# A change to a kernel

A Trainium2 kernel in raw Bass. Each change is traced through the code before it is run; then its result is given, and at the end why.

## The inputs

From the reference program:

~~~python
D_MODEL = 2048
BATCH = 1
SEQ = 256
DEPTH = 4
N_MIXERS = 3
ROPE_THETA = 10000.0
EPS = 1e-6
NEG = -1e30
DA_QK_DIM = 128
DA_V_DIM = 2 * DA_QK_DIM
DA_HEADS = D_MODEL // DA_V_DIM
DA_WIDTH = DA_HEADS * DA_V_DIM
DA_QBLOCK = 128
DA_IN = 2 * DA_HEADS * DA_QK_DIM * 2 + DA_WIDTH + DA_WIDTH
SW_HEAD_DIM = 64
SW_Q_HEADS = D_MODEL // SW_HEAD_DIM
SW_KV_HEADS = SW_Q_HEADS // 8
SW_GROUP = SW_Q_HEADS // SW_KV_HEADS
SW_WIDTH = SW_Q_HEADS * SW_HEAD_DIM
WINDOW = 128
SW_IN = SW_WIDTH + 2 * SW_KV_HEADS * SW_HEAD_DIM + SW_WIDTH
ML_HEADS = 8
ML_V_DIM = D_MODEL // ML_HEADS
ML_QK_DIM = ML_V_DIM // 2
ML_WIDTH = ML_HEADS * ML_V_DIM
ML_CHUNK = 64
ML_IN = 2 * ML_HEADS * ML_QK_DIM + ML_WIDTH + ML_WIDTH + 2 * ML_HEADS + ML_WIDTH
N_A = (DEPTH + 2) // 3
N_B = (DEPTH + 1) // 3
N_C = DEPTH // 3
kernel_name = "hybrid_diffattn_swa_sink_mlstm_gated"
_drawn_inputs = setup_inputs
def setup_inputs(seed: int = 0) -> dict:
    key = jax.random.key(seed)
    ks = jax.random.split(key, 16)
    f32 = jnp.float32
    nrm = lambda k, shape, s: jax.random.normal(k, shape, f32) * s
    x = jax.random.normal(ks[0], (BATCH, SEQ, D_MODEL), f32)
    positions = jnp.broadcast_to(jnp.arange(SEQ, dtype=jnp.int32), (BATCH, SEQ))
    norm_g = 1.0 + nrm(ks[1], (DEPTH, D_MODEL), 0.02)
    final_g = 1.0 + nrm(ks[2], (D_MODEL,), 0.02)
    da_w_in = nrm(ks[3], (N_A, D_MODEL, DA_IN), D_MODEL ** -0.5)
    da_w_out = nrm(ks[4], (N_A, DA_WIDTH, D_MODEL), DA_WIDTH ** -0.5)
    da_lambda = nrm(ks[5], (N_A, 4, DA_QK_DIM), 0.1)
    da_subln_g = 1.0 + nrm(ks[6], (N_A, DA_V_DIM), 0.02)
    sw_w_in = nrm(ks[7], (N_B, D_MODEL, SW_IN), D_MODEL ** -0.5)
    sw_w_out = nrm(ks[8], (N_B, SW_WIDTH, D_MODEL), SW_WIDTH ** -0.5)
    sw_sinks = nrm(ks[9], (N_B, SW_Q_HEADS), 0.5)
    ml_w_in = nrm(ks[10], (N_C, D_MODEL, ML_IN), D_MODEL ** -0.5)
    ib = nrm(ks[11], (N_C, ML_HEADS), 0.1)
    fb = 3.0 + nrm(ks[12], (N_C, ML_HEADS), 0.5)
    ml_b_gates = jnp.concatenate([ib, fb], axis=-1)
    ml_w_out = nrm(ks[13], (N_C, ML_WIDTH, D_MODEL), ML_WIDTH ** -0.5)
    ml_norm_g = 1.0 + nrm(ks[14], (N_C, ML_V_DIM), 0.02)
    return {"x": x, "positions": positions, "norm_g": norm_g, "final_g": final_g,
            "da_w_in": da_w_in, "da_w_out": da_w_out, "da_lambda": da_lambda, "da_subln_g": da_subln_g,
            "sw_w_in": sw_w_in, "sw_w_out": sw_w_out, "sw_sinks": sw_sinks,
            "ml_w_in": ml_w_in, "ml_b_gates": ml_b_gates, "ml_w_out": ml_w_out, "ml_norm_g": ml_norm_g}
def setup_inputs(seed=0):
    import zlib
    import numpy as np
    out = dict(_drawn_inputs(seed))
    spreads = {}
    factors = {'final_g': 2.766, 'da_subln_g': 4.482, 'sw_sinks': 5.723, 'ml_norm_g': 8.0}
    for name, (base, spread) in spreads.items():
        noise = np.random.default_rng([zlib.crc32(name.encode()), seed]).standard_normal(out[name].shape)
        drawn = base * np.exp(spread * noise) if base else spread * noise
        out[name] = __import__('jax').numpy.asarray(drawn.astype(out[name].dtype))
    for name, factor in factors.items():
        out[name] = (out[name] * factor).astype(out[name].dtype)
    return out
~~~

## The kernel

This version passes the check below. Parts that the changes do not touch are left out, as marked.

~~~python
import math
from contextlib import ExitStack
import numpy as np
import concourse.bass as bass
from concourse import mybir
P = 128
F32 = mybir.dt.float32
F32R = mybir.dt.float32r
I32 = mybir.dt.int32
ALU = mybir.AluOpType
ACT = mybir.ActivationFunctionType
AX_X = mybir.AxisListType.X
D = 2048
S = 256
T = S // P
KC = D // P
JW = 512
# ... lines 18 to 20 left out
ITERS = 4
# ... lines 22 to 27 left out
HEAD_JOBS = {"da": 0, "sw": 1, "ml": 0}
ITER_JOBS = {"da": 4, "sw": 2, "ml": 4}
ITER_EMPTIED_BY = {"da": ["act", "act", "dve", "dve"], "sw": ["act", "dve"], "ml": ["act", "dve", "act", "dve"]}
OUT_JOBS = D // JW
BLK = 3 * P
OUT_ORDER = ([(0, p) for p in range(6)] + [(1, p) for p in range(6)] + [(0, 6), (0, 7), (1, 6), (1, 7)]
             + [(n, p) for n in (2, 3) for p in range(PAIRS)])
X_SUM, X_TURN, X_SPLIT, X_END = (18, 20, 27, 3), (16, 18, 25, 1), (20, 22, 29, 5), (14, 16, 24, 32)
# ... lines 36 to 44 stand in the diff
COUNTS = {
# ... lines 46 to 53 stand in the diff
    "v_staged":  ((0, 0, 0), (0, 0, 0), (0, 1, 0), (0, 0, 0)),
# ... lines 55 to 62 stand in the diff
    "exp_done":  ((0, 0, 0), (0, 8, 0), (0, 16, 0), (0, 2, 0)),
    "diff_done": ((0, 0, 0), (0, 4, 0), (0, 0, 0), (0, 0, 0)),
    "sink_arg":  ((0, 0, 0), (0, 0, 0), (0, 2, 0), (0, 0, 0)),
# ... lines 66 to 77 left out
        for l, kind in enumerate(kinds):
# ... lines 79 to 88 left out
def in_iter(l, name, i, n):
    head, per, _ = _counts(l, name)
    return i * per + (BASE[name][l] + head + n)
# ... lines 92 to 96 left out
    for kind, _ in LAYERS:
# ... lines 98 to 104 left out
JOB0, LOOP0, OUT0, EMPTIED_BY = _jobs()
NJOBS = len(EMPTIED_BY)
J0_LAST = NJOBS - 1
def emptied(l, j, i=0):
# ... lines 109 to 111 left out
    step = 2 * sum(w == who for w in EMPTIED_BY[LOOP0[l]:LOOP0[l] + per]) if in_loop else 0
    return who, i * step + 2 * sum(w == who for w in EMPTIED_BY[:j + 1])
class Own:
    def __init__(self, eng, sem):
        self.eng, self.sem, self.n, self.more = eng, sem, 0, 0
    def step(self, instruction):
        instruction.then_inc(self.sem, 1)
        self.n += 1
# ... lines 120 to 134 left out
        self.l, self.kind, self.phase, self.i, self.idx = l, LAYERS[l][0], phase, i, idx
# ... lines 136 to 138 left out
    def due(self, when):
        if self.phase == "iter" and when == self.idx:
            return self.i
        if self.phase == "iter" and when == self.idx + self.period and not self.first:
            return self.i - 1
        if self.phase == "out" and when == self.idx + self.period:
            return ITERS - 1
        return None
# ... lines 147 to 151 left out
def walk(eng, l, pair, own=None, who=None):
    kind = LAYERS[l][0]
# ... lines 154 to 170 left out
def build(nc, x, positions, norm_g, final_g, da_w_in, da_w_out, da_lambda, da_subln_g, sw_w_in, sw_w_out,
          sw_sinks, ml_w_in, ml_b_gates, ml_w_out, ml_norm_g, freqs, out):
    ctx = ExitStack()
    with ctx:
        def sb(name, shape, dt=F32):
            return ctx.enter_context(nc.sbuf_tensor(name, shape, dt))
        def sem(name):
            return ctx.enter_context(nc.semaphore(name))
        xres = sb("xres", [P, T, D])
        xt_hi, xt_lo = sb("xt_hi", [P, KC, S], F32R), sb("xt_lo", [P, KC, S], F32R)
        ot_hi, ot_lo = sb("ot_hi", [P, KC, S], F32R), sb("ot_lo", [P, KC, S], F32R)
        raw = sb("raw", [P, RING, JW])
        w_hi, w_lo = sb("w_hi", [P, RING, JW], F32R), sb("w_lo", [P, RING, JW], F32R)
        qs, gs = (sb(n, [P, T, JW]) for n in ("qs", "gs"))
        shared = sb("shared", [P, D])
        ks = shared[:, 0:T * JW].rearrange("p (t n) -> p t n", t=T)
        rope_a, rope_b = shared[:, 2 * JW:3 * JW], shared[:, 3 * JW:4 * JW]
        ang = shared[:, 0:T * 96].rearrange("p (t n) -> p t n", t=T)
        turns_flat, red_flat = (shared[:, 512 * n:512 * n + 2 * T * 96] for n in (1, 2))
        turns, red = (a.rearrange("p (a t n) -> p a t n", a=2, t=T) for a in (turns_flat, red_flat))
        wide = shared[:].rearrange("p (h n) -> p h n", h=8)
# ... lines 192 to 198 stand in the diff
        ident, ones = sb("ident", [P, P]), sb("ones", [P, P])
        tri = sb("tri", [P, P])
# ... lines 201 to 208 left out
        cos_b, sin_b = sb("cos_b", [P, T, 32]), sb("sin_b", [P, T, 2, 32])
        pos_i, pos_f = sb("pos_i", [P, T], I32), sb("pos_f", [P, T])
# ... lines 211 to 217 stand in the diff
        x_ss, x_sum, x_ms = sb("x_ss", [P, T, 5]), sb("x_sum", [P, T]), sb("x_ms", [P, T])
        rstd, rstd_half = sb("rstd", [P, T]), sb("rstd_half", [P, T])
# ... lines 220 to 233 left out
        with ExitStack() as place:
            qT, kT = (place.enter_context(nc.sbuf_tensor(n, [P, 4, S], F32)) for n in ("qT", "kT"))
            v_all = place.enter_context(nc.sbuf_tensor("v_all", [P, T * 2 * VW], F32))
        with ExitStack() as place:
            q_split = place.enter_context(nc.sbuf_tensor("q_split", [P, 8, S], F32R))
            k_hi, k_lo = (place.enter_context(nc.sbuf_tensor(n, [P, S], F32R)) for n in ("k_hi", "k_lo"))
        picks, m_split = sb("picks", [P, 8, P], F32R), sb("m_split", [P, S], F32R)
        fold = sb("fold", [32, 16])
# ... lines 242 to 247 stand in the diff
        def q_turned(b, a):
            return tp[b][64 * a:64 * a + 64, :].rearrange("p (c n) -> p c n", c=2)
        vs_row, gs_row = (a[0:8].rearrange("p t n -> p (t n)") for a in (vs, gs))
# ... lines 251 to 253 left out
        gate_rows = th[0:32, 0, 0:S]
        def bank(name):
            return ctx.enter_context(nc.psum_tensor(name, [P, 512], F32))
        acc = [[bank(f"acc{b}{t}") for t in range(T)] for b in range(2)]
        tp = [bank(f"tp{b}") for b in range(2)]
        sc = [bank(f"sc{b}") for b in range(2)]
# ... lines 260 to 266 left out
        full = {n: sem(n + "_full") for n in ("tp_0", "tp_1", "sc_0", "sc_1")}
        free = {n: sem(n + "_free") for n in ("tp_0", "tp_1", "sc_0", "sc_1")}
        sig = {n: sem(n) for n in COUNTS if n not in full}
# ... lines 270 to 281 left out
        def wait_emptied(eng, l, j, i=0):
            who, value = emptied(l, j, i)
            eng.wait_ge(act_emptied if who == "act" else dve_emptied, value)
# ... lines 285 to 289 left out
        def _(sp):
# ... lines 291 to 343 left out
            for l, (kind, n) in enumerate(LAYERS):
                w_in = {"da": da_w_in, "sw": sw_w_in, "ml": ml_w_in}[kind][n]
                w_out = {"da": da_w_out, "sw": sw_w_out, "ml": ml_w_out}[kind][n]
                def iteration(i):
                    J = LOOP0[l] + ITER_JOBS[kind] * i
# ... lines 349 to 433 left out
        def _(act):
# ... lines 435 to 489 left out
            def evac(l, J, i, b, dst, heads=None):
                act.wait_ge(pairs_done, PAIRS * (J + 1))
                act.wait_ge(rstd_ready, 2 * l + 2)
                for t in range(T):
# ... lines 494 to 496 left out
                    act.activation(dst[:, t], src, ACT.Copy, scale=rstd[:, t:t + 1]).then_inc(act_emptied, 1)
            def v_evac(l, J, i, b, dst, heads=None):
                act.wait_ge(pairs_done, PAIRS * (J + 1))
                act.wait_ge(rstd_ready, 2 * l + 2)
                for t in range(T):
# ... lines 502 to 504 left out
                    act.activation(dst[:, t], src, ACT.Copy, scale=rstd[:, t:t + 1]).then_inc(sig["v_hi"], 1)
# ... lines 506 to 510 left out
            def take(dst, name, b_ap, index):
                act.wait_ge(full[name], index + 1)
                act.activation(dst, b_ap, ACT.Copy).then_inc(free[name], 1)
# ... lines 514 to 520 left out
            def squares(l, i, h, scale=None):
                ml = LAYERS[l][0] == "ml"
                act.wait_ge(full[f"sc_{h}"], in_iter(l, f"sc_{h}", i, 2 if ml else 3))
                if ml:
                    act.wait_ge(full[f"tp_{h}"], in_iter(l, f"tp_{h}", i, 2))
# ... lines 526 to 532 left out
            def o_turned_hi(l, i, b, index):
                turned_hi(lambda c: ot_hi[:, bass.ds(4 * i + c, 1), :].rearrange("p a n -> p (a n)"), b, f"tp_{b}",
                          index, [scale_col(l, 0), scale_col(l, 1)])
            def side_da(w, l):
# ... lines 537 to 552 left out
                for h in range(2):
                    if (i := w.due(DA["p_copy"][h])) is not None:
                        act.wait_ge(full[f"tp_{h}"], in_iter(l, f"tp_{h}", i, 3))
                        act.activation(p_hi[:, h, :], tp[h][:, 0:BLK], ACT.Copy).then_inc(sig["p_hi"], 1)
# ... lines 557 to 559 left out
                if (i := w.due(DA["g_tanh"])) is not None:
                    tanh_half(l, job(i, 3), i, 1 - par, th)
                if (i := w.due(DA["o_split"])) is not None:
                    for b in range(2):
                        o_turned_hi(l, i, b, in_iter(l, f"tp_{b}", i, 3))
            def side_sw(w, l):
# ... lines 566 to 571 stand in the diff
                    act.wait_ge(full["sc_1"], in_iter(l, "sc_1", i, 1))
                    act.activation(k_hi[:], sc[1][:, 0:S], ACT.Copy).then_inc(sig["split_hi"], 1)
                if (i := w.due(SW["q_copy"])) is not None:
                    for b in range(2):
                        act.wait_ge(full[f"tp_{b}"], in_iter(l, f"tp_{b}", i, 1))
                        for a in range(2):
                            act.activation(q_part(True, b, a), q_turned(b, a), ACT.Copy).then_inc(sig["split_hi"], 1)
# ... lines 579 to 597 stand in the diff
                    return LOOP0[l] + 4 * i + j
                par = LOOP0[l] % 2
                if w.phase == "iter" and w.first:
                    if w.idx in (6, 7):
                        if w.idx == 7:
                            act.wait_ge(picks_ready, 1)
                        part = slice(0, P) if w.idx == 6 else slice(32, 40)
                        one = ident[part, part.start:part.start + 8]
# ... lines 606 to 612 left out
                    if w.idx == 17:
                        act.wait_ge(full["tp_1"], in_head(l, "tp_1", 3))
                        act.activation(exp_nm[:], tp[1][:, 0:16].rearrange("p (t h) -> p t h", t=T), ACT.Exp, scale=-1.0)\
                           .then_inc(free["tp_1"], 1)
# ... lines 617 to 628 left out
                for h in range(2):
                    if (i := w.due(ML["weigh"][h])) is not None:
                        act.wait_ge(sig["p_whole"], in_iter(l, "p_whole", i, h + 1))
                        act.activation(p_hi[:, h, :], scr[:, 2 + h, :], ACT.Copy).then_inc(sig["p_hi"], 1)
# ... lines 633 to 649 left out
            def pair(w, j0, i, j, p):
                J = j0 + ITER_JOBS[w.kind] * i
# ... lines 652 to 666 left out
                act.activation(w_hi[:, q:q + 2, :], raw[:, q:q + 2, :], ACT.Copy).then_inc(hi_ready, 1)
# ... lines 668 to 674 left out
            for t in range(T):
                act.wait_ge(rstd_ready, 2 * NL + t + 1)
                for n in (1, 2):
                    part = xres[:, t, JW * n:JW * n + JW]
# ... lines 679 to 682 left out
        def _(pe):
            def fill_wait(name, index):
                if not isinstance(index, int) or index > 0:
                    pe.wait_ge(free[name], index)
            def turn(dst, src, last=None):
                n = src.shape[0]
                m = pe.transpose(dst, src, ident[0:n, 0:n])
                if last is not None:
                    m.then_inc(full[last], 1)
            def turn_four(src, index, b):
                fill_wait(f"tp_{b}", index)
# ... lines 694 to 721 left out
            def mixed(h, index):
                name = f"sc_{h}"
                fill_wait(name, index)
                va, vb = ((da_v_hi[:, t, S * h:S * h + S], da_v_lo[:, t, S * h:S * h + S]) for t in range(T))
                _, last = weighted(sc[h][:, 0:S], sc[h][:, S:2 * S], h, va, vb)
                last.then_inc(full[name], 1)
            def side_da(w, l):
# ... lines 729 to 734 left out
                for m in range(4):
                    if (i := w.due(DA["score"] + m)) is not None:
# ... lines 737 to 739 left out
                        fill_wait(name, in_iter(l, name, i, m // 2))
                        pe.matmul(s[:, 0:P], qT[:, m, 0:P], kT[:, m, 0:P], start=True, stop=True)
                        pe.matmul(s[:, P:BLK], qT[:, m, P:S], kT[:, m, :], start=True, stop=True).then_inc(full[name], 1)
                for h in range(2):
                    if (i := w.due(DA["p_T"][h])) is not None:
                        pe.wait_ge(sig["diff_done"], in_iter(l, "diff_done", i, 2 * h + 2))
                        fill_wait(f"tp_{h}", in_iter(l, f"tp_{h}", i, 2))
                        for c in range(3):
                            turn(tp[h][:, P * c:P * c + P], scr[:, 2 * h, P * c:P * c + P], f"tp_{h}" if c == 2 else None)
                    if (i := w.due(DA["pv"][h])) is not None:
                        pe.wait_ge(free[f"tp_{h}"], in_iter(l, f"tp_{h}", i, 3))
                        wait_emptied(pe, l, LOOP0[l] + 2, i)
                        mixed(h, in_iter(l, f"sc_{h}", i, 2))
                if (i := w.due(DA["o_T"])) is not None:
                    for b in range(2):
                        pe.wait_ge(free[f"sc_{b}"], in_iter(l, f"sc_{b}", i, 3))
                    turn_eight(lambda t: gs[:, t, :], [in_iter(l, f"tp_{b}", i, 3) for b in range(2)])
            def side_sw(w, l):
                if (i := w.due(SW["k_T"])) is not None:
                    pe.wait_ge(sig["k_staged"], in_iter(l, "k_staged", i, 1))
                    fill_wait("sc_1", in_iter(l, "sc_1", i, 0))
                    for t in range(T):
                        turn(sc[1][:, P * t:P * t + P], k_stage[:, t, :, :].rearrange("p a n -> p (a n)"),
                             "sc_1" if t == 1 else None)
# ... lines 764 to 782 stand in the diff
                        if h == 0:
                            pe.wait_ge(free["sc_1"], in_iter(l, "sc_1", i, 1))
# ... lines 785 to 788 left out
                        fill_wait("sc_0", in_iter(l, "sc_0", i, h))
                        q = q_split[:, h, :]
                        pe.matmul(sc[0][:, 0:P], q[:, 0:P], k_hi[:, 0:P], start=True, stop=False)
                        pe.matmul(sc[0][:, 0:P], q[:, 0:P], k_lo[:, 0:P], start=False, stop=True)
                        pe.matmul(sc[0][:, P:BLK], q[:, P:S], k_hi[:], start=True, stop=False)
                        pe.matmul(sc[0][:, P:BLK], q[:, P:S], k_lo[:], start=False, stop=True).then_inc(full["sc_0"], 1)
                for h in range(8):
                    if (i := w.due(SW["p_T"] + h)) is not None:
                        b = h % 2
                        pe.wait_ge(sig["exp_done"], in_iter(l, "exp_done", i, 2 * h + 2))
                        fill_wait(f"tp_{b}", in_iter(l, f"tp_{b}", i, 1 + h // 2))
# ... lines 800 to 807 stand in the diff
                                turn(tp[b][:, S * c + P * t:S * c + P * t + P],
                                     gs[:, t, P * (2 * b + c):P * (2 * b + c) + P], f"tp_{b}" if c + t == 2 else None)
            def gates(w, l):
                if w.idx == 2:
                    for b in range(2):
                        pe.wait_ge(free[f"tp_{b}"], in_head(l, f"tp_{b}", 0))
                    for k in range(KC):
                        pe.matmul(tp[0][0:32, 0:S], wg_both[:, k, :], xt_hi[:, k, :], start=k == 0, stop=False)
                        m = pe.matmul(tp[0][0:32, 0:S], wg_both[:, k, :], xt_lo[:, k, :], start=False, stop=k == KC - 1)
                    m.then_inc(full["tp_0"], 1)
                if w.idx == 4:
                    pe.wait_ge(free["tp_0"], in_head(l, "tp_0", 1))
                    for t in range(T):
                        m = pe.matmul(tp[1][:, 16 * t:16 * t + 16], gate_rows[:, P * t:P * t + P], fold[:], start=True, stop=True)
                    m.then_inc(full["tp_1"], 1)
                if w.idx == 7:
# ... lines 824 to 826 left out
                    pe.matmul(tp[1][:, 16:24], ones[:], lf[:, 0, :], start=True, stop=True).then_inc(full["tp_1"], 1)
# ... lines 828 to 835 left out
                for n in range(4):
                    if w.idx == 13 + n // 2 * 2:
# ... lines 838 to 841 left out
                        fill_wait(f"sc_{b}", in_head(l, f"sc_{b}", n // 2))
                        for c in range(2):
                            m = pe.matmul(sc[b][:, S * c:S * c + S], picks[:, 2 * n + c, :], m_split[:], start=True, stop=True)
                        m.then_inc(full[f"sc_{b}"], 1)
            def side_ml(w, l):
                if w.phase == "iter" and w.first:
                    gates(w, l)
                if (i := w.due(ML["qk_T"])) is not None:
                    wait_emptied(pe, l, LOOP0[l], i)
                    turn_eight(lambda t: qs[:, t, :], [in_iter(l, f"tp_{b}", i, 0) for b in range(2)])
                for h in range(2):
                    if (i := w.due(ML["score"][h])) is not None:
                        for b in range(2):
                            pe.wait_ge(free[f"tp_{b}"], in_iter(l, f"tp_{b}", i, 1))
                        fill_wait(f"sc_{h}", in_iter(l, f"sc_{h}", i, 0))
                        pe.matmul(sc[h][:, 0:S], kT[:, h, 0:P], qT[:, h, :], start=True, stop=True)
                        pe.matmul(sc[h][:, S:BLK], kT[:, h, P:S], qT[:, h, P:S], start=True, stop=True)\
                          .then_inc(full[f"sc_{h}"], 1)
                    if (i := w.due(ML["pv"][h])) is not None:
                        wait_emptied(pe, l, LOOP0[l] + 1, i)
                        pe.wait_ge(free[f"sc_{h}"], in_iter(l, f"sc_{h}", i, 1))
                        pe.wait_ge(gate_dve, 7)
                        fill_wait(f"sc_{h}", in_iter(l, f"sc_{h}", i, 1))
                        fill_wait(f"tp_{h}", in_iter(l, f"tp_{h}", i, 1))
                        pe.wait_ge(sig["p_lo"], in_iter(l, "p_lo", i, h + 1))
                        va, vb = ((ml_v_hi[:, t, h, :], ml_v_lo[:, t, h, :]) for t in range(T))
                        first, last = weighted(ml_values(h, 0), ml_values(h, 1), h, va, vb)
                        first.then_inc(full[f"sc_{h}"], 1)
                        last.then_inc(full[f"tp_{h}"], 1)
                if (i := w.due(ML["o_T"])) is not None:
                    for b in range(2):
                        pe.wait_ge(free[f"sc_{b}"], in_iter(l, f"sc_{b}", i, 2))
                    turn_eight(lambda t: gs[:, t, :], [in_iter(l, "tp_0", i, 2), in_iter(l, "tp_1", i, 2)])
            sides = {"da": side_da, "sw": side_sw, "ml": side_ml}
            def inputs_ready(w, j, p):
                if w.start and j == 0:
                    pe.wait_ge(free[f"tp_{p % 2}"], in_out(-1, f"tp_{p % 2}", p // 2 + 1))
# ... lines 879 to 885 stand in the diff
                        pe.wait_ge(free[name], in_out(w.l - 1, name, 3 if p == 0 else 4))
            def pair(w, j0, i, j, p):
                J = j0 + ITER_JOBS[w.kind] * i
                w.first_job_of_layer = j0 == JOB0[w.l] and (w.phase == "head" or w.first)
                pe.wait_ge(lo_ready, PAIRS * J + p + 1)
                slot = 2 * (p % LAG)
                if w.phase == "out":
# ... lines 893 to 905 left out
                hi, lo = (ot_hi, ot_lo) if w.phase == "out" else (xt_hi, xt_lo)
                def chunk(k, t):
# ... lines 908 to 933 left out
                if w.start and w.idx == 5:
                    pe.wait_ge(gains_in, 48)
                    fill_wait("sc_1", 1)
                    pe.transpose(sc[1][:, 0:6], rows[64:70, :], ident[64:70, 64:70]).then_inc(full["sc_1"], 1)
# ... lines 938 to 946 left out
        def _(dve):
# ... lines 948 to 978 left out
            dve.tensor_copy(gcol[:, 0:64], sc[1][:, 0:64]).then_inc(free["sc_1"], 1)
# ... lines 980 to 1006 left out
                    dve.tensor_copy(gcol[:, 64:70], sc[1][:, 0:6]).then_inc(free["sc_1"], 1)
# ... lines 1008 to 1040 left out
            def o_turned_lo(l, i, b, index, nth):
                pick = lambda buf, c: buf[:, bass.ds(4 * i + c, 1), :].rearrange("p a n -> p (a n)")
                turned_lo(lambda c: pick(ot_lo, c), lambda c: pick(ot_hi[:].bitcast(F32), c), b, f"tp_{b}", index,
                          [scale_col(l, 0), scale_col(l, 1)], in_iter(l, "t_hi", i, 2 * nth))
# ... lines 1045 to 1048 left out
            def take(dst, name, b_ap, index):
                dve.wait_ge(full[name], index + 1)
                dve.tensor_copy(dst, b_ap).then_inc(free[name], 1)
# ... lines 1052 to 1083 left out
            def gate(l, J, i, b, base_ap=None):
# ... lines 1085 to 1098 left out
            def mix(l, i, factors):
                wait_emptied(dve, l, LOOP0[l] + 3, i)
                for h in range(2):
                    for t in range(T):
                        part = gs[:, t, S * h:S * h + S]
# ... lines 1104 to 1111 left out
            def v_rest(l, i, b, hi, lo, heads=None):
                for t in range(T):
                    dve.wait_ge(sig["v_hi"], in_iter(l, "v_hi", i, t + 1))
# ... lines 1115 to 1119 left out
            def side_da(w, l):
                n_da = LAYERS[l][1]
                par = LOOP0[l] % 2
                for t in range(T):
                    if (i := w.due(DA["q_evac"] + t)) is not None:
                        wait_emptied(dve, l, LOOP0[l], i)
                        rope(qs, t, 4, 64, cos_a, sin_a, JW, in_iter(l, "roped", i, t))
                    if (i := w.due(DA["k_evac"] + t)) is not None:
                        wait_emptied(dve, l, LOOP0[l] + 1, i)
# ... lines 1129 to 1153 left out
                for h in range(2):
                    if (i := w.due(DA["p_copy"][h])) is not None:
                        dve.wait_ge(full[f"tp_{h}"], in_iter(l, f"tp_{h}", i, 3))
                        dve.wait_ge(sig["p_hi"], in_iter(l, "p_hi", i, h + 1))
                        dve.tensor_tensor(p_lo[:, h, :], tp[h][:, 0:BLK], p_hi[:, h, :].bitcast(F32), ALU.subtract)\
                           .then_inc(free[f"tp_{h}"], 1)
                if (i := w.due(DA["gate"])) is not None:
                    gate(l, LOOP0[l] + 4 * i + 3, i, 1 - par)
                if (i := w.due(DA["mix"])) is not None:
                    dve.wait_ge(sig["o_rstd"], in_iter(l, "o_rstd", i, 2))
                    mix(l, i, o_rs)
                if (i := w.due(DA["o_split"])) is not None:
                    for b in range(2):
# ... lines 1167 to 1172 stand in the diff
                        rope(ks, t, 4, 32, cos_b, sin_b, S, in_head(l, "roped", t))
                    if (i := w.due(SW["q_evac"] + t)) is not None:
                        wait_emptied(dve, l, LOOP0[l], i)
                        rope(qs, t, 8, 32, cos_b, sin_b, JW, in_iter(l, "roped", i, t))
                if (i := w.due(SW["k_stage"])) is not None:
                    dve.wait_ge(sig["roped"], in_head(l, "roped", 2))
# ... lines 1179 to 1186 stand in the diff
                    dve.tensor_tensor(k_lo[:], sc[1][:, 0:S], k_hi[:].bitcast(F32), ALU.subtract).then_inc(free["sc_1"], 1)
                if (i := w.due(SW["q_copy"])) is not None:
                    for b in range(2):
                        dve.wait_ge(full[f"tp_{b}"], in_iter(l, f"tp_{b}", i, 1))
                        for a in range(2):
                            dve.wait_ge(sig["split_hi"], in_iter(l, "split_hi", i, 2 + 2 * b + a))
                            op = dve.tensor_tensor(q_part(False, b, a), q_turned(b, a), q_part(True, b, a).bitcast(F32),
                                                   ALU.subtract)
# ... lines 1195 to 1198 left out
                for g in range(2):
                    four = slice(4 * g, 4 * g + 4)
                    if (i := w.due(SW["den"][g])) is not None:
                        dve.wait_ge(sig["sink_exp"], in_iter(l, "sink_exp", i, g + 1))
                        dve.wait_ge(sig["exp_done"], in_iter(l, "exp_done", i, 8 * g + 8))
# ... lines 1204 to 1235 stand in the diff
                        dve.wait_ge(sig["neg_max"], in_iter(l, "neg_max", i, 4 * g + 4))
                        minus = sink_cur[:, four].unsqueeze(2).to_broadcast([P, 4, T])
                        dve.tensor_tensor(sink_t[:, four, :], neg_max_t[:, four, :], minus, ALU.subtract)\
                           .then_inc(sig["sink_arg"], 1)
                if (i := w.due(SW["gate"])) is not None:
                    gate(l, LOOP0[l] + 2 * i + 1, i, 1 - par)
            def gates(w, l):
# ... lines 1243 to 1245 left out
                if w.idx == 7:
                    dve.wait_ge(full["tp_0"], in_head(l, "tp_0", 1))
                    chain(dve.tensor_tensor(fold[:], ident[0:32, 0:16], ident[0:32, 16:32], ALU.add))
                    dve.tensor_copy(gate_rows, tp[0][0:32, 0:S]).then_inc(free["tp_0"], 1)
                if w.idx == 9:
                    dve.wait_ge(full["tp_1"], in_head(l, "tp_1", 1))
                    dve.wait_ge(rstd_ready, 2 * l + 2)
                    own.step(dve.scalar_tensor_tensor(gz[:, 0, :], tp[1][:, 0:16], rstd[:, 0:1], gbias[:], ALU.mult, ALU.add))
                    dve.scalar_tensor_tensor(gz[:, 1, :], tp[1][:, 16:32], rstd[:, 1:2], gbias[:], ALU.mult, ALU.add)\
                       .then_inc(free["tp_1"], 1)
                    own.wait()
                    dve.wait_ge(free["tp_1"], in_head(l, "tp_1", 1))
                    z = gz[:, :, 8:16]
                    dve.scalar_tensor_tensor(lf_a[:], z, -1.0, z, ALU.mult, ALU.min).then_inc(gate_dve, 1)
                if w.idx == 10:
                    dve.wait_ge(gate_act, 1)
                    dve.tensor_scalar(lf_u[:], lf_e[:], 1.0, None, ALU.add).then_inc(gate_dve, 1)
# ... lines 1263 to 1268 left out
                    dve.scalar_tensor_tensor(lf[:], gz[:, :, 8:16], 0.0, lf[:], ALU.min, ALU.add).then_inc(gate_dve, 1)
                if w.idx == 12:
                    dve.wait_ge(full["tp_1"], in_head(l, "tp_1", 2))
                    dve.tensor_copy(F_t[:].rearrange("p a b -> p (a b)"), tp[1][:, 0:24]).then_inc(free["tp_1"], 1)
                    dve.wait_ge(free["tp_1"], in_head(l, "tp_1", 2))
                    own.step(dve.tensor_tensor(rcol[:, 2, :], gz[:, 1, 0:8], F_t[:, 1, :], ALU.subtract))
                    chain(dve.tensor_tensor(rcol[:, 0, :], gz[:, 0, 0:8], F_t[:, 0, :], ALU.subtract))
                    dve.tensor_tensor(rcol[:, 1, :], rcol[:, 0, :], F_t[:, 2, :], ALU.add).then_inc(gate_dve, 1)
                if w.idx == 14:
                    dve.wait_ge(full["tp_0"], in_head(l, "tp_0", 2))
                    r = tp[0][0:8, :].rearrange("p (a t n) -> p a t n", a=2, t=T)
                    own.step(dve.tensor_copy(run_a[:, :, PAD:PAD + P], r[:, 0]))
                    dve.tensor_copy(F_r[:], r[:, 1]).then_inc(free["tp_0"], 1)
                    dve.wait_ge(free["tp_0"], in_head(l, "tp_0", 2))
                    own.wait()
                for n in range(7):
                    if w.idx == 14 + n // 4:
                        step = 2 ** n
# ... lines 1287 to 1289 left out
                if w.idx == 20:
                    dve.wait_ge(free["sc_1"], in_head(l, "sc_1", 2))
                    own.step(dve.memset(ml_v_hi[:, :, :, S:VW].bitcast(F32), 1.0))
                    dve.memset(ml_v_lo[:, :, :, S:VW].bitcast(F32), 0.0).then_inc(gate_dve, 1)
                if w.idx == 15:
# ... lines 1295 to 1299 left out
                    hi, lo = (m_split[at:at + 8].rearrange("p (t n) -> p t n", t=T) for at in (0, 32))
                    dve.tensor_tensor(m_r[:], top, F_r[:], ALU.add).then_inc(gate_dve, 1)
                    chain(dve.tensor_copy(hi, top))
                    dve.tensor_tensor(lo, top, hi.bitcast(F32), ALU.subtract).then_inc(gate_dve, 1)
# ... lines 1304 to 1367 left out
            def final_gain(n):
                dve.wait_ge(final_in, 16)
                dve.wait_ge(sig["x_sq"], in_out(NL - 1, "x_sq", 2 * n + 2))
                for t in range(T):
                    part = xres[:, t, JW * n:JW * n + JW]
                    dve.tensor_tensor(part, part, shared[:, JW * n:JW * n + JW], ALU.mult).then_inc(y_gained, 1)
            def add_residual(l, n):
                b = (OUT0[l] + n) % 2
                dve.wait_ge(pairs_done, PAIRS * OUT0[l] + X_END[n])
                for t in range(T):
                    part = xres[:, t, JW * n:JW * n + JW]
                    dve.tensor_tensor(part, part, acc[b][t][:], ALU.add).then_inc(dve_emptied, 1)
            def pair(w, j0, i, j, p):
                J = j0 + ITER_JOBS[w.kind] * i
# ... lines 1382 to 1402 left out
            part = xres[:, 1, JW * last:]
            chain(dve.tensor_tensor(part, part, acc[J0_LAST % 2][1][:], ALU.add))
            def add_and_square(t, n):
                cols = slice(JW * last + S * n, JW * last + S * n + S)
                part = xres[:, t, cols]
# ... lines 1408 to 1413 left out
            for t in range(T):
# ... lines 1415 to 1423 left out
                part = xres[:, t, 0:JW]
# ... lines 1425 to 1448 left out
~~~

## The check

Each version is built for the chip and then run in the instruction-level simulator with its race detector on. The run must end, and the outputs must be finite and agree with the reference within bounds. A version can fail by a data race, a semaphore race, a deadlock, NaN or inf, wrong values, a read of memory that it has not written, or a refusal by the build. The simulator fills memory that was never written with NaN and refuses most reads of bytes that still belong to an earlier tile.

## Change 1, to the kernel above

~~~diff
--- before.py
+++ after.py
@@ -36,9 +36,10 @@
 DA = dict(q_evac=11, q_T=10, q_copy=14, k_evac=19, k_T=18, k_copy=22, v_evac=27,
           score=20, softmax=24, diff=(26, 28), p_T=(24, 26), p_copy=(28, 30), pv=(26, 28), ssq=(30, 32),
           g_tanh=35, gate=36, mix=37, o_T=35, o_split=39)
-SW = dict(kv_evac=3, k_stage=10, v_stage=12, k_T=10, k_copy=14, q_evac=11, q_T=11, q_copy=15,
-          score=12, softmax=16, p_T=14, p_copy=18, pv=16, sink=(20, 24), den=(22, 26),
-          g_tanh=19, gate=20, mix=(23, 27), o_T=(21, 25), o_split=(25, 29))
+SW = dict(kv_evac=3, k_stage=10, v_stage=14, k_T=10, k_copy=14, q_evac=11, q_T=11, q_copy=15,
+          score=12, softmax=16, p_T=14, p_copy=18, pv=(17, 19, 21, 23), o_sum=(22, 24, 26, 28),
+          sink=(20, 24), den=(22, 25), g_tanh=19, gate=20, g_scale=(23, 26), g_T=(21, 24),
+          o_gate=(25, 28), o_hi=(26, 29), o_lo=(27, 30))
 ML = dict(qk_evac=11, qk_T=15, qk_copy=19, score=(17, 18), decay=(18, 19), weigh=(21, 22),
           v_evac=19, pv=(20, 21), den=25, ssq=26, comb=29, o_tanh=27,
           g_tanh=35, gate=36, mix=37, o_T=35, o_split=39)
@@ -46,8 +47,8 @@
     "tp_0":      ((0, 0, 4), (0, 4, 4), (0, 6, 4), (2, 3, 4)),
     "tp_1":      ((0, 0, 4), (0, 4, 4), (0, 6, 4), (3, 3, 4)),
     "sc_0":      ((0, 0, 0), (0, 3, 0), (0, 8, 0), (2, 2, 0)),
-    "sc_1":      ((2, 0, 0), (0, 3, 0), (0, 3, 0), (2, 2, 0)),
-    "t_hi":      ((0, 0, 16), (0, 4, 16), (0, 4, 16), (0, 4, 16)),
+    "sc_1":      ((2, 0, 0), (0, 3, 0), (0, 5, 0), (2, 2, 0)),
+    "t_hi":      ((0, 0, 16), (0, 4, 16), (0, 2, 16), (0, 4, 16)),
     "x_sq":      ((0, 0, 8), (0, 0, 8), (0, 0, 8), (0, 0, 8)),
     "roped":     ((0, 0, 0), (0, 4, 0), (2, 2, 0), (0, 0, 0)),
     "k_staged":  ((0, 0, 0), (0, 0, 0), (0, 1, 0), (0, 0, 0)),
@@ -55,8 +56,11 @@
     "split_hi":  ((0, 0, 0), (0, 0, 0), (0, 5, 0), (0, 0, 0)),
     "split_lo":  ((0, 0, 0), (0, 0, 0), (0, 2, 0), (0, 0, 0)),
     "neg_max":   ((0, 0, 0), (0, 4, 0), (0, 8, 0), (0, 0, 0)),
-    "v_hi":      ((0, 0, 0), (0, 2, 0), (0, 0, 0), (0, 2, 0)),
-    "p_hi":      ((0, 0, 0), (0, 2, 0), (0, 0, 0), (0, 2, 0)),
+    "v_hi":      ((0, 0, 0), (0, 2, 0), (0, 1, 0), (0, 2, 0)),
+    "p_hi":      ((0, 0, 0), (0, 2, 0), (0, 8, 0), (0, 2, 0)),
+    "o_rest":    ((0, 0, 0), (0, 0, 0), (0, 4, 0), (0, 0, 0)),
+    "g_scaled":  ((0, 0, 0), (0, 0, 0), (0, 2, 0), (0, 0, 0)),
+    "ot_done":   ((0, 0, 0), (0, 0, 0), (0, 2, 0), (0, 0, 0)),
     "p_whole":   ((0, 0, 0), (0, 0, 0), (0, 0, 0), (0, 2, 0)),
     "p_lo":      ((0, 0, 0), (0, 0, 0), (0, 0, 0), (0, 2, 0)),
     "decay_arg": ((0, 0, 0), (0, 0, 0), (0, 0, 0), (0, 2, 0)),
@@ -192,7 +196,6 @@
         th = sb("th", [P, T, JW])
         scr = sb("scr", [P, 8, BLK])
         scr_flat = scr[:].rearrange("p a b -> p (a b)")
-        pT = sb("pT", [P, 2, BLK])
         p_hi, p_lo = sb("p_hi", [P, 2, BLK], F32R), sb("p_lo", [P, 2, BLK], F32R)
         v_hi, v_lo = (sb(n, [P, T * 2 * (S + 2)], F32R) for n in ("v_hi", "v_lo"))
         junk_o, junk_x = sb("junk_o", [P, S]), sb("junk_x", [P, JW])
@@ -211,7 +214,7 @@
         freq = sb("freq", [P, 96])
         lam_s, lam = sb("lam_s", [P, 2, 2]), sb("lam", [P, 2])
         sinks, sink_cur = sb("sinks", [P, 32]), sb("sink_cur", [P, 8])
-        k_stage, v_stage = sb("k_stage", [P, T, 2, 64]), sb("v_stage", [P, T, 64])
+        k_stage = sb("k_stage", [P, T, 2, 64])
         row_max, neg_max_t = sb("row_max", [P, 8, T]), sb("neg_max_t", [P, 8, T])
         exp_sum, exp_inv = sb("exp_sum", [P, 8, T]), sb("exp_inv", [P, 8, T])
         sink_t = sb("sink_t", [P, 8, T])
@@ -242,6 +245,11 @@
         vs = v_all[:, 0:T * JW].rearrange("p (t n) -> p t n", t=T)
         da_v_hi, da_v_lo = (a[:, 0:T * JW].rearrange("p (t n) -> p t n", t=T) for a in (v_hi, v_lo))
         ml_v_hi, ml_v_lo = (a[:].rearrange("p (t h n) -> p t h n", t=T, h=2) for a in (v_hi, v_lo))
+        sw_p_hi, sw_p_lo = ([own, other[:, 0:2 * BLK].rearrange("p (h n) -> p h n", h=2)]
+                            for own, other in ((p_hi, v_hi), (p_lo, v_lo)))
+        v_both = v_hi[:, 2 * BLK:2 * BLK + 2 * P].rearrange("p (t n) -> p t n", t=T)
+        th_rows = th[:].rearrange("p t (c n) -> p (t c) n", c=2)
+        o_rest = sb("o_rest", [64, 2, S])
         def q_part(hi, b, a):
             at = 64 * (a if hi else 1 - a)
             return q_split[at:at + 64].rearrange("p (b c a) n -> p b a c n", b=2, a=2)[:, b, a]
@@ -566,6 +574,10 @@
                 par = LOOP0[l] % 2
                 if w.phase == "iter" and w.first and w.idx == SW["kv_evac"]:
                     evac(l, JOB0[l], 0, JOB0[l] % 2, ks)
+                if (i := w.due(SW["v_stage"])) is not None:
+                    wait_emptied(act, l, JOB0[l])
+                    act.wait_ge(full["sc_1"], in_iter(l, "sc_1", i, 0))
+                    act.activation(v_both[:, :, 0:64], ks[:, :, bass.ds(64 * i + S, 64)], ACT.Copy).then_inc(sig["v_hi"], 1)
                 if (i := w.due(SW["q_evac"])) is not None:
                     evac(l, LOOP0[l] + 2 * i, i, par, qs)
                 if (i := w.due(SW["k_copy"])) is not None:
@@ -579,19 +591,34 @@
                 for h in range(8):
                     if (i := w.due(SW["softmax"] + h)) is not None:
                         exps(l, i, h, h)
-                    if h % 2 == 0 and (i := w.due(SW["p_copy"] + h)) is not None:
-                        take(pT[:, 0, :], "tp_0", tp[0][:, 0:BLK], in_iter(l, "tp_0", i, 1 + h // 2))
+                    if (i := w.due(SW["p_copy"] + h)) is not None:
+                        b, g = h % 2, h // 2
+                        if b == 0:
+                            act.wait_ge(full["sc_1"], in_iter(l, "sc_1", i, g))
+                        act.wait_ge(full[f"tp_{b}"], in_iter(l, f"tp_{b}", i, 2 + g))
+                        act.activation(sw_p_hi[g % 2][:, b, :], tp[b][:, 0:BLK], ACT.Copy).then_inc(sig["p_hi"], 1)
                 for g in range(2):
                     if (i := w.due(SW["sink"][g])) is not None:
                         act.wait_ge(sig["sink_arg"], in_iter(l, "sink_arg", i, g + 1))
                         part = sink_t[:, 4 * g:4 * g + 4, :]
                         act.activation(part, part, ACT.Exp).then_inc(sig["sink_exp"], 1)
                 if (i := w.due(SW["g_tanh"])) is not None:
+                    if not (isinstance(i, int) and i == 0):
+                        act.wait_ge(sig["ot_done"], in_iter(l, "ot_done", i, 0))
                     tanh_half(l, LOOP0[l] + 2 * i + 1, i, 1 - par, th)
             def side_sw_first(w, l):
+                for g in range(4):
+                    if (i := w.due(SW["o_sum"][g])) is not None:
+                        act.wait_ge(full["sc_1"], in_iter(l, "sc_1", i, 2 + g))
+                        if g or not isinstance(i, int) or i:
+                            act.wait_ge(free["sc_1"], in_iter(l, "sc_1", i, 1 + g))
+                        act.activation(o_rest[:].rearrange("p a n -> p (a n)"), sc[1][64:P, :], ACT.Copy)\
+                           .then_inc(sig["o_rest"], 1)
                 for b in range(2):
-                    if (i := w.due(SW["o_split"][b])) is not None:
-                        o_turned_hi(l, i, b, in_iter(l, f"tp_{b}", i, 5))
+                    if (i := w.due(SW["o_hi"][b])) is not None:
+                        act.wait_ge(free[f"tp_{b}"], in_iter(l, f"tp_{b}", i, 6))
+                        act.activation(ot_hi[:, bass.ds(4 * i + 2 * b, 2), :], th_rows[:, 2 * b:2 * b + 2, :], ACT.Copy)\
+                           .then_inc(sig["t_hi"], 1)
             to_view = scr_flat[:, 4 * BLK:4 * BLK + T * JW].rearrange("p (t n) -> p t n", t=T)
             def side_ml(w, l):
                 def job(i, j):
@@ -764,19 +791,19 @@
                 if (i := w.due(SW["q_T"])) is not None:
                     pe.wait_ge(sig["roped"], in_iter(l, "roped", i, 2))
                     turn_eight(lambda t: qs[:, t, :], [in_iter(l, f"tp_{b}", i, 0) for b in range(2)])
-                for h in range(8):
-                    if (i := w.due(SW["pv"] + h)) is not None:
-                        b, g = h % 2, h // 4
-                        pe.wait_ge(free[f"tp_{b}"], in_iter(l, f"tp_{b}", i, 2 + h // 2))
+                for g in range(4):
+                    if (i := w.due(SW["pv"][g])) is not None:
+                        for b in range(2):
+                            pe.wait_ge(free[f"tp_{b}"], in_iter(l, f"tp_{b}", i, 2 + g))
                         pe.wait_ge(sig["v_staged"], in_iter(l, "v_staged", i, 1))
-                        if h % 4 == 0:
-                            fill_wait("sc_1", in_iter(l, "sc_1", i, 1 + g))
-                        o0, o1 = (sc[1][:, S * t + 64 * (h % 4):S * t + 64 * (h % 4) + 64] for t in range(T))
-                        pe.matmul(o0, pT[:, b, 0:P], v_stage[:, 0, :], start=True, stop=True)
-                        pe.matmul(o1, pT[:, b, P:2 * P], v_stage[:, 0, :], start=True, stop=False)
-                        m = pe.matmul(o1, pT[:, b, 2 * P:BLK], v_stage[:, 1, :], start=False, stop=True)
-                        if h % 4 == 3:
-                            m.then_inc(full["sc_1"], 1)
+                        fill_wait("sc_1", in_iter(l, "sc_1", i, 1 + g))
+                        oT = sc[1][:].rearrange("p (a n) -> p a n", a=2)
+                        hi, lo = sw_p_hi[g % 2], sw_p_lo[g % 2]
+                        pe.matmul(oT, v_both[:, 0, :], hi[:, :, 0:S], start=True, stop=False)
+                        pe.matmul(oT, v_both[:, 0, :], lo[:, :, 0:S], start=False, stop=False)
+                        pe.matmul(oT[:, :, P:S], v_both[:, 1, :], hi[:, :, S:BLK], start=False, stop=False)
+                        pe.matmul(oT[:, :, P:S], v_both[:, 1, :], lo[:, :, S:BLK], start=False, stop=True)\
+                          .then_inc(full["sc_1"], 1)
                 for h in range(8):
                     if (i := w.due(SW["score"] + h)) is not None:
                         b = h // 4
@@ -800,8 +827,8 @@
                         for c in range(3):
                             turn(tp[b][:, P * c:P * c + P], scr[:, h, P * c:P * c + P], f"tp_{b}" if c == 2 else None)
                 for b in range(2):
-                    if (i := w.due(SW["o_T"][b])) is not None:
-                        pe.wait_ge(free["sc_1"], in_iter(l, "sc_1", i, 2 + b))
+                    if (i := w.due(SW["g_T"][b])) is not None:
+                        pe.wait_ge(sig["g_scaled"], in_iter(l, "g_scaled", i, b + 1))
                         fill_wait(f"tp_{b}", in_iter(l, f"tp_{b}", i, 5))
                         for c in range(2):
                             for t in range(T):
@@ -879,7 +906,10 @@
                     return
                 for b in {0: (0, 1), 6: (0,), 7: (1,)}.get(p, ()):
                     name = f"tp_{b}"
-                    if w.phase == "out" and j == 0:
+                    if w.phase == "out" and j == 0 and w.kind == "sw":
+                        pe.wait_ge(sig["ot_done"], in_iter(w.l, "ot_done", ITERS - 2 if p == 0 else ITERS - 1,
+                                                           2 if p == 0 else b + 1))
+                    elif w.phase == "out" and j == 0:
                         uses = _counts(w.l, name)[1]
                         pe.wait_ge(free[name], in_iter(w.l, name, ITERS - 2 if p == 0 else ITERS - 1, uses))
                     if w.first_job_of_layer:
@@ -1167,6 +1197,19 @@
                         o_turned_lo(l, i, b, in_iter(l, f"tp_{b}", i, 3), b)
             def side_sw(w, l):
                 par = LOOP0[l] % 2
+                for g in range(4):
+                    if (i := w.due(SW["o_sum"][g])) is not None:
+                        if g == 0:
+                            wait_emptied(dve, l, LOOP0[l] + 1, i)
+                        dve.wait_ge(full["sc_1"], in_iter(l, "sc_1", i, 2 + g))
+                        dve.wait_ge(sig["o_rest"], in_iter(l, "o_rest", i, g + 1))
+                        for a in range(2):
+                            op = dve.tensor_tensor(th_rows[64 * a:64 * a + 64, g, :], sc[1][0:64, S * a:S * a + S],
+                                                   o_rest[:, a, :], ALU.add)
+                            if a == 0:
+                                own.step(op)
+                            else:
+                                op.then_inc(free["sc_1"], 1)
                 for t in range(T):
                     if w.phase == "iter" and w.first and w.idx == SW["kv_evac"] + 1 + t:
                         wait_emptied(dve, l, JOB0[l])
@@ -1179,8 +1222,10 @@
                     for a in range(2):
                         own.step(dve.tensor_copy(k_stage[:, :, a, :], ks[:, :, bass.ds(64 * i, 64)]))
                     dve.tensor_copy(sink_cur[:], sinks[:, bass.ds(8 * i, 8)]).then_inc(sig["k_staged"], 1)
-                if (i := w.due(SW["v_stage"])) is not None:
-                    dve.tensor_copy(v_stage[:], ks[:, :, bass.ds(64 * i + S, 64)]).then_inc(sig["v_staged"], 1)
+                if (i := w.due(SW["v_stage"] + 1)) is not None:
+                    dve.wait_ge(sig["v_hi"], in_iter(l, "v_hi", i, 1))
+                    dve.tensor_tensor(v_both[:, :, 64:P], ks[:, :, bass.ds(64 * i + S, 64)], v_both[:, :, 0:64].bitcast(F32),
+                                      ALU.subtract).then_inc(sig["v_staged"], 1)
                 if (i := w.due(SW["k_copy"])) is not None:
                     dve.wait_ge(full["sc_1"], in_iter(l, "sc_1", i, 1))
                     dve.wait_ge(sig["split_hi"], in_iter(l, "split_hi", i, 1))
@@ -1204,32 +1249,38 @@
                         chain(dve.tensor_tensor(exp_sum[:, four, :], exp_sum[:, four, :], sink_t[:, four, :], ALU.add))
                         own.step(dve.reciprocal(exp_inv[:, four, :], exp_sum[:, four, :]))
                 for g in range(2):
-                    if (i := w.due(SW["mix"][g])) is not None:
+                    if (i := w.due(SW["g_scale"][g])) is not None:
                         four = slice(4 * g, 4 * g + 4)
                         wait_emptied(dve, l, LOOP0[l] + 1, i)
-                        dve.wait_ge(full["sc_1"], in_iter(l, "sc_1", i, 2 + g))
                         own.wait()
                         for t in range(T):
-                            o = sc[1][:, S * t:S * t + S].rearrange("p (h n) -> p h n", h=4)
-                            tmp = th[:, t, S * g:S * g + S]
+                            part = gs[:, t, S * g:S * g + S].rearrange("p (h n) -> p h n", h=4)
                             inv = exp_inv[:, four, t:t + 1].to_broadcast([P, 4, 64])
-                            own.step(dve.tensor_tensor(tmp.rearrange("p (h n) -> p h n", h=4), o, inv, ALU.mult))
+                            op = dve.tensor_tensor(part, part, inv, ALU.mult)
+                            if t == 1:
+                                op.then_inc(sig["g_scaled"], 1)
+                for b in range(2):
+                    rows_b = th_rows[:, 2 * b:2 * b + 2, :]
+                    if (i := w.due(SW["o_gate"][b])) is not None:
+                        dve.wait_ge(full[f"tp_{b}"], in_iter(l, f"tp_{b}", i, 6))
                         own.wait()
-                        for t in range(T):
-                            part = gs[:, t, S * g:S * g + S]
-                            op = dve.tensor_tensor(part, part, th[:, t, S * g:S * g + S], ALU.mult)
-                            if t == 1:
-                                op.then_inc(free["sc_1"], 1)
-                for b in range(2):
-                    if (i := w.due(SW["o_split"][b])) is not None:
-                        o_turned_lo(l, i, b, in_iter(l, f"tp_{b}", i, 5), b)
+                        dve.tensor_tensor(th[:, b, :], tp[b][:], th[:, b, :], ALU.mult).then_inc(free[f"tp_{b}"], 1)
+                    if (i := w.due(SW["o_lo"][b])) is not None:
+                        dve.wait_ge(sig["t_hi"], in_iter(l, "t_hi", i, b + 1))
+                        chunk = bass.ds(4 * i + 2 * b, 2)
+                        dve.tensor_tensor(ot_lo[:, chunk, :], rows_b, ot_hi[:].bitcast(F32)[:, chunk, :], ALU.subtract)\
+                           .then_inc(sig["ot_done"], 1)
                 for h in range(8):
                     if (i := w.due(SW["softmax"] + h)) is not None:
                         if h == 0:
                             dve.wait_ge(sig["k_staged"], in_iter(l, "k_staged", i, 1))
                         row_maxima(l, i, h, h, 0, in_iter(l, "sc_0", i, h), mask_sw)
-                    if h % 2 and (i := w.due(SW["p_copy"] + h)) is not None:
-                        take(pT[:, 1, :], "tp_1", tp[1][:, 0:BLK], in_iter(l, "tp_1", i, 1 + h // 2))
+                    if (i := w.due(SW["p_copy"] + 1 + h)) is not None:
+                        b, g = h % 2, h // 2
+                        dve.wait_ge(full[f"tp_{b}"], in_iter(l, f"tp_{b}", i, 2 + g))
+                        dve.wait_ge(sig["p_hi"], in_iter(l, "p_hi", i, h + 1))
+                        dve.tensor_tensor(sw_p_lo[g % 2][:, b, :], tp[b][:, 0:BLK], sw_p_hi[g % 2][:, b, :].bitcast(F32),
+                                          ALU.subtract).then_inc(free[f"tp_{b}"], 1)
                 for g in range(2):
                     four = slice(4 * g, 4 * g + 4)
                     if (i := w.due(SW["sink"][g])) is not None:
~~~

### Trace

1. The hunks in order.
 - SW schedule: `v_stage` moves to 14. `pv` becomes (17,19,21,23). `o_sum`, `g_scale`, `g_T`, `o_gate`, `o_hi` and `o_lo` are added. `mix`, `o_T` and `o_split` go.
 - COUNTS: sw `sc_1` 3 to 5, `t_hi` 4 to 2, `v_hi` 1, `p_hi` 8, and new `o_rest`, `g_scaled`, `ot_done`.
 - Buffers: `pT` and `v_stage` are removed. `sw_p_hi`, `sw_p_lo`, `v_both`, `th_rows` and `o_rest` are added.
 - ACT: v high half, `p_copy` for all heads, `ot_done` wait before `g_tanh`, `o_rest` copy, `o_hi`.
 - PE: `pv` produces transposed output in sc_1, `g_T` turns the gate into tp_b, and the layer-end wait uses `ot_done`.
 - DVE: `o_sum`, v low half, `g_scale`, `o_gate`, `o_lo`, `p_copy` low halves at `SW["p_copy"] + 1 + h`.

2. Do the views fit? `v_hi` holds 2*2*258 = 1032 elements. The second p buffer takes 0..767 and `v_both` takes 768..1023. `th_rows` has 4 rows of 256, row g = 2t+c. All are inside their tensors.

3. Are the new operands legal? `oT` is [128, 2, 256] fp32, 2 KiB, one bank. The moving operand `hi[:, :, 0:S]` has 512 columns, the stationary one 128, both F32R. `o_sum` reads one PSUM and one SBUF tensor, both starting at partition 0. `o_gate` reads one PSUM tensor, within the one-PSUM-input limit the Trainium skill's PSUM page gives for VectorE.

4. Is the accumulation right? The first matmul, `start=True`, covers the bank. The next adds all columns, and the last two add only columns P:S of each head. The bits were set by the first, so the sum is v0·P(q, k0) for both query blocks plus v1·P(q1, k1). Rows 0:64 hold the v-high product and 64:128 the v-low product, which `o_sum` adds. Head 2g+a goes to partitions 64a of chunk g, matching the gate's `P * (2 * b + c)` columns.

5. Can `p_copy` overwrite a buffer that pv still reads? sc_1 fills per iteration: `k_T` is 1, pv g is 2+g. ACT at even h waits `full["sc_1"]` at 5i+g. For g=2 that is 5i+2, so pv 0 has finished with buffer 0. For g=3 it is pv 1. For g=0 it is all five fills of the previous iteration. This is covered for the odd head too, since ACT queues it later.

6. Is `v_both` safe? ACT's write waits for `full["sc_1"]` at 5i, hence pv 3 of i-1. DVE waits `v_hi`, and PE waits `v_staged`, which follows both. Closed.

7. Is `o_rest` safe? For g>0 ACT waits `free["sc_1"]` at 5i+1+g, which DVE's `o_sum` g-1 brings. For g=0 and later iterations, 5i+1 includes the k copy after the last `o_sum`. Closed.

8. Does `o_sum` overwrite th before gate has read it? `wait_emptied(dve, l, LOOP0[l] + 1, i)` needs the gate job's DVE evacuation. `g_tanh` of i waits `ot_done` at 2i, so `o_lo` of i-1 is over. Closed.

9. The tp_0 cycle within one iteration. Fills: `q_T` is 1, `p_T` for h=0,2,4,6 gives 2,3,4,5, and `g_T[0]` is 6, matching the count of 6. Frees: `q_copy` 1; `p_copy` low halves h=0,2,4,6 give 2,3,4,5; `o_gate[0]` gives 6. pv's wait of `2 + g` confirms that numbering.

10. Can PE reach `g_T[0]` fill 6? At index 21 it waits `g_scaled` at 1 (DVE index 23), then `fill_wait(f"tp_{b}", in_iter(l, f"tp_{b}", i, 5))`, that is free tp_0 at 6i+5 over the base. Only the low-half subtract of h=6 makes the fifth free. That subtract is due at 18+1+6 = 25 on DVE.

11. What does DVE do at index 25? `o_gate=(25, 28)`, so `o_gate[0]` is due at 25 too. The order of `side_sw` on DVE in the printed code is: `o_sum`, ropes, `k_stage`, v low half, `k_copy`, `q_copy`, `den`, `g_scale`, then `for b in range(2)` with `o_gate` and `o_lo`, then `for h in range(8)` with `softmax` and `p_copy`. Thus `o_gate[0]` is issued before the h=6 subtract.

12. Numbers for i=0, base omitted. Before index 25, frees of tp_0 come from `q_copy` (15), h=0 (19), h=2 (21), h=4 (23): total 4. At 25 DVE runs `dve.wait_ge(full[f"tp_{b}"], in_iter(l, f"tp_{b}", i, 6))`, needing 6. PE has issued five fills: `q_T` and `p_T` at 14, 16, 18, 20. The sixth is `g_T[0]`, held by `free >= 5`. The fifth free stands behind DVE's own wait. The wait on full tp_0 at 6 and the wait on free tp_0 at 5 hold each other.

13. Could another line supply the fifth free? ACT's `p_copy` now increments only `p_hi`; the old `take(pT[:, 0, :], "tp_0", ...)`, which freed tp_0 from ACT without depending on DVE, was removed. `fill_wait` skips only integer indices not above 0. A lookahead of either engine does not help, because both waits sit in order in their own streams. The left-out lines of `walk` cannot split this function, since both blocks lie in one `side_sw` call.

14. For b=1: `o_gate[1]` is at 28, the h=7 subtract at 26, and `g_T[1]` at 24. That order is sound, so only b=0 is caught.

15. Other index distances: pv g on PE at 17+2g waits on DVE at 20+2g, three steps ahead. The ring depth is in left-out lines, so nothing is decided from it. The layer-end `ot_done` waits are reached only later.

16. Weighing: arithmetic, layout and buffer guards trace cleanly up to index 25 of the first sliding-window iteration. There DVE waits for a PE fill that needs a later DVE instruction, on every schedule. The forecast is a deadlock in the second layer, before any wrong value could reach the output.

Verdict before the run: it deadlocks (chance of passing: 3 in 100).

### Result

The version read memory that it had not written, or went out of bounds.

~~~text
RuntimeError: Attempt to read data for sbuf tensor q_split (id: 80) accessed memory that's potentially conflicting with
  - o_rest (line 180, 
~~~

## Trying a fix

The message says that a read of `q_split` meets bytes shared with `o_rest`; it is cut after "line 180," and gives no address. `q_split` is allocated inside `with ExitStack() as place`, which releases its bytes when it closes. The later `picks`, `m_split` and `fold` take 4096 + 1024 + 64 = 5184 bytes per partition from that base, likely by stack order. The added `o_rest = sb("o_rest", [64, 2, S])` then takes 5184 to 7232, inside the 8192 of `q_split`, and is live in the same layer. It needs bytes of its own, before the overlays, where the removed `pT` leaves 3072. Two faults behind it are mended too: steps 10 to 12's cycle, and `o_gate[1]`, which reads row 3 of `th_rows` with no wait for the second add of `o_sum[3]`.

~~~diff
--- before.py
+++ after.py
@@ -39,5 +39,5 @@
 SW = dict(kv_evac=3, k_stage=10, v_stage=14, k_T=10, k_copy=14, q_evac=11, q_T=11, q_copy=15,
           score=12, softmax=16, p_T=14, p_copy=18, pv=(17, 19, 21, 23), o_sum=(22, 24, 26, 28),
-          sink=(20, 24), den=(22, 25), g_tanh=19, gate=20, g_scale=(23, 26), g_T=(21, 24),
+          sink=(20, 24), den=(22, 25), g_tanh=19, gate=20, g_scale=(23, 26), g_T=(22, 24),
           o_gate=(25, 28), o_hi=(26, 29), o_lo=(27, 30))
 ML = dict(qk_evac=11, qk_T=15, qk_copy=19, score=(17, 18), decay=(18, 19), weigh=(21, 22),
@@ -199,4 +199,5 @@
         p_hi, p_lo = sb("p_hi", [P, 2, BLK], F32R), sb("p_lo", [P, 2, BLK], F32R)
         v_hi, v_lo = (sb(n, [P, T * 2 * (S + 2)], F32R) for n in ("v_hi", "v_lo"))
+        o_rest = sb("o_rest", [64, 2, S])
         junk_o, junk_x = sb("junk_o", [P, S]), sb("junk_x", [P, JW])
         ident, ones = sb("ident", [P, P]), sb("ones", [P, P])
@@ -250,5 +251,4 @@
         v_both = v_hi[:, 2 * BLK:2 * BLK + 2 * P].rearrange("p (t n) -> p t n", t=T)
         th_rows = th[:].rearrange("p t (c n) -> p (t c) n", c=2)
-        o_rest = sb("o_rest", [64, 2, S])
         def q_part(hi, b, a):
             at = 64 * (a if hi else 1 - a)
@@ -1260,15 +1260,4 @@
                             if t == 1:
                                 op.then_inc(sig["g_scaled"], 1)
-                for b in range(2):
-                    rows_b = th_rows[:, 2 * b:2 * b + 2, :]
-                    if (i := w.due(SW["o_gate"][b])) is not None:
-                        dve.wait_ge(full[f"tp_{b}"], in_iter(l, f"tp_{b}", i, 6))
-                        own.wait()
-                        dve.tensor_tensor(th[:, b, :], tp[b][:], th[:, b, :], ALU.mult).then_inc(free[f"tp_{b}"], 1)
-                    if (i := w.due(SW["o_lo"][b])) is not None:
-                        dve.wait_ge(sig["t_hi"], in_iter(l, "t_hi", i, b + 1))
-                        chunk = bass.ds(4 * i + 2 * b, 2)
-                        dve.tensor_tensor(ot_lo[:, chunk, :], rows_b, ot_hi[:].bitcast(F32)[:, chunk, :], ALU.subtract)\
-                           .then_inc(sig["ot_done"], 1)
                 for h in range(8):
                     if (i := w.due(SW["softmax"] + h)) is not None:
@@ -1282,4 +1271,16 @@
                         dve.tensor_tensor(sw_p_lo[g % 2][:, b, :], tp[b][:, 0:BLK], sw_p_hi[g % 2][:, b, :].bitcast(F32),
                                           ALU.subtract).then_inc(free[f"tp_{b}"], 1)
+                for b in range(2):
+                    rows_b = th_rows[:, 2 * b:2 * b + 2, :]
+                    if (i := w.due(SW["o_gate"][b])) is not None:
+                        dve.wait_ge(full[f"tp_{b}"], in_iter(l, f"tp_{b}", i, 6))
+                        dve.wait_ge(free["sc_1"], in_iter(l, "sc_1", i, 3 + 2 * b))
+                        own.wait()
+                        dve.tensor_tensor(th[:, b, :], tp[b][:], th[:, b, :], ALU.mult).then_inc(free[f"tp_{b}"], 1)
+                    if (i := w.due(SW["o_lo"][b])) is not None:
+                        dve.wait_ge(sig["t_hi"], in_iter(l, "t_hi", i, b + 1))
+                        chunk = bass.ds(4 * i + 2 * b, 2)
+                        dve.tensor_tensor(ot_lo[:, chunk, :], rows_b, ot_hi[:].bitcast(F32)[:, chunk, :], ALU.subtract)\
+                           .then_inc(sig["ot_done"], 1)
                 for g in range(2):
                     four = slice(4 * g, 4 * g + 4)
~~~

`o_rest` no longer shares bytes with `q_split`, and its 2048 bytes are fewer than the 3584 of the removed `pT` and `v_stage`. The h=6 subtract now precedes `o_gate[0]`, so the fifth free reaches PE. With `g_T[0]` at 22 PE waits three indices ahead, as `pv` does. The `sc_1` waits at 3 and 5 count frees that DVE has already issued. A ring cycle in left-out lines or another race may remain, but the printed waits close. Chance of passing: 73 in 100.

The patched version passed the check.

The pass bears out that the refused read of `q_split` goes once `o_rest` is allocated before the closed scopes; it was not run on a chip. The byte offsets rest on stack order, which no printed line or message shows. The patch cures the fault and gives up one index of `g_T[0]`. "It needs bytes of its own, before the overlays" is too narrow: it could also stand inside the second `place`, after `k_lo`. The reordering, the `g_T` shift, whose margin rests on left-out ring lines, and the `sc_1` waits were not tested alone.

## Why change 1 failed

The rule is that tensors whose uses overlap in time may not share bytes, whatever semaphores order their own accesses. It comes from the stated check and the message. By stack order, `q_split` already shared bytes before the change with `qT` and `kT` of the first closed scope, which the "da" and "ml" layers use, and with `picks`, `m_split` and `fold`, which serve the "ml" gates. The printed "sw" code uses none of them.

PE's score of head 7 reads `q_split[:, 7]`, which starts at byte 7168, and is due at 19. `pv[0]`, which leads to the first `o_rest` copy, is due at 17, so that read is a likely victim; the message names no instruction. If the bytes fall as stack order says and that read comes after the copy, ACT's copy on a chip overwrites query values still to be read (not run).

Two further rules apply, neither shown by a run alone. A wait may not stand ahead, in its own queue, of an increment that it needs directly or through another engine. A DVE result needs a semaphore wait or an explicit drain before DVE reads it again: the Trainium skill's VectorE page says the DRAIN after every DVE op does not make such a read safe.

The trace in hindsight. Step 2 asked only whether the views fit their parents. Step 7 called `o_rest` safe on its semaphores, and no step asked where its allocation lands. The closed `with ExitStack() as place:` blocks just above were the sign. Step 16's claim that "buffer guards trace cleanly" was therefore false.

The deadlock of steps 10 to 13 recounts correctly. The simulator stopped on the overlap before reaching it, so it was a second fault, not the first (not run). The patched version issues the h=6 subtract ahead of `o_gate[0]` at 25 and does not have it.

Step 8 looked only at the overwrite of `th`, and no step checked the read after write on DVE. The second `o_sum` operation increments `free["sc_1"]`, not `own`, so where no `own` step follows it, `own.wait()` before `o_gate` does not cover it. For b=0, `pv[2]` on PE has already waited for those adds before `g_T[0]`; for b=1 nothing does in the last iteration, where `o_sum[3]` and `o_gate[1]` both fall at 28 with no `own` step between them.

To carry over. When a change adds an SBUF tensor after a scoped allocation has closed, add up which freed bytes it takes and compare its live range with that of every tensor that uses those bytes. A later deadlock does not outrank an overlap touched earlier.
